# A change to a kernel

A Trainium2 kernel in Tile. Each change is traced through the code before it is run; then its result is given, and at the end why.

## The inputs

From the reference program:

~~~python
D_MODEL = 1024
BATCH = 1
SEQ = 256
DEPTH = 2
D_PLE = 256
D_POOL = 512
D_CONV = D_MODEL - D_POOL
POOL_WINDOWS = (2, 4, 8, 16)
N_POOL_GROUPS = len(POOL_WINDOWS)
POOL_GROUP_DIM = D_POOL // N_POOL_GROUPS
CONV_WIDTH = 31
D_IN_PROJ = D_POOL + 2 * D_CONV
D_FF_DENSE = 2816
N_EXPERTS = 8
TOP_K = 2
D_FF_EXPERT = 3584
N_DENSE = (DEPTH + 1) // 2
N_MOE = DEPTH // 2
DEEPNORM_ALPHA = (2.0 * DEPTH) ** 0.25
DEEPNORM_BETA = (8.0 * DEPTH) ** -0.25
LN_EPS = 1e-5
kernel_name = "hybrid_pool_conformer_moe_deepnorm"
_drawn_inputs = setup_inputs
def setup_inputs(seed: int = 0) -> dict:
    key = jax.random.key(seed)
    ks = iter(jax.random.split(key, 32))
    f32 = jnp.float32
    def nrm(shape, scale):
        return jax.random.normal(next(ks), shape, f32) * scale
    def gain(shape):
        return 1.0 + nrm(shape, 0.02)
    L = DEPTH
    return {
        "x": nrm((BATCH, SEQ, D_MODEL), 1.0),
        "p": nrm((DEPTH, BATCH, SEQ, D_PLE), 1.0),
        "w_in": nrm((L, D_MODEL, D_IN_PROJ), D_MODEL ** -0.5),
        "pool_w": nrm((L, N_POOL_GROUPS, POOL_GROUP_DIM, POOL_GROUP_DIM), POOL_GROUP_DIM ** -0.5),
        "pool_scale": gain((L, D_POOL)),
        "conv_w": nrm((L, CONV_WIDTH, D_CONV), CONV_WIDTH ** -0.5),
        "conv_b": nrm((L, D_CONV), 0.02),
        "conv_ln_g": gain((L, D_CONV)),
        "conv_ln_b": nrm((L, D_CONV), 0.02),
        "conv_pw": nrm((L, D_CONV, D_CONV), D_CONV ** -0.5),
        "w_out": nrm((L, D_MODEL, D_MODEL), DEEPNORM_BETA * D_MODEL ** -0.5),
        "ln1_g": gain((L, D_MODEL)),
        "ln1_b": nrm((L, D_MODEL), 0.02),
        "dense_w1": nrm((N_DENSE, D_MODEL, D_FF_DENSE), D_MODEL ** -0.5),
        "dense_w3": nrm((N_DENSE, D_MODEL, D_FF_DENSE), D_MODEL ** -0.5),
        "dense_w2": nrm((N_DENSE, D_FF_DENSE, D_MODEL), DEEPNORM_BETA * D_FF_DENSE ** -0.5),
        "router_w": nrm((N_MOE, D_MODEL, N_EXPERTS), D_MODEL ** -0.5),
        "exp_w1": nrm((N_MOE, N_EXPERTS, D_MODEL, D_FF_EXPERT), D_MODEL ** -0.5),
        "exp_w3": nrm((N_MOE, N_EXPERTS, D_MODEL, D_FF_EXPERT), D_MODEL ** -0.5),
        "exp_w2": nrm((N_MOE, N_EXPERTS, D_FF_EXPERT, D_MODEL), DEEPNORM_BETA * D_FF_EXPERT ** -0.5),
        "ln2_g": gain((L, D_MODEL)),
        "ln2_b": nrm((L, D_MODEL), 0.02),
        "ple_gate_w": nrm((L, D_MODEL, D_MODEL), D_MODEL ** -0.5),
        "ple_w": nrm((L, D_PLE, D_MODEL), DEEPNORM_BETA * D_PLE ** -0.5),
    }
def setup_inputs(seed=0):
    import zlib
    import numpy as np
    out = dict(_drawn_inputs(seed))
    spreads = {}
    factors = {'pool_scale': 7.327, 'conv_b': 5.899, 'conv_ln_g': 7.109, 'conv_ln_b': 8.0}
    for name, (base, spread) in spreads.items():
        noise = np.random.default_rng([zlib.crc32(name.encode()), seed]).standard_normal(out[name].shape)
        drawn = base * np.exp(spread * noise) if base else spread * noise
        out[name] = __import__('jax').numpy.asarray(drawn.astype(out[name].dtype))
    for name, factor in factors.items():
        out[name] = (out[name] * factor).astype(out[name].dtype)
    return out
~~~

## The kernel

This version passes the check below. Parts that the changes do not touch are left out, as marked.

~~~python
from contextlib import ExitStack
import numpy as np
import concourse.bass as bass
import concourse.tile as tile
from concourse import mybir
from concourse._compat import with_exitstack
F32 = mybir.dt.float32
F32R = mybir.dt.float32r
I32 = mybir.dt.int32
AF = mybir.ActivationFunctionType
ALU = mybir.AluOpType
AX = mybir.AxisListType
PSUM = bass.MemoryType.PSUM
P = 128
D = 1024
S = 256
L = 2
KD = D // P
NPOOL = 512
NCONV = 512
TAPS = 31
NG = 4
POOL_WINDOWS = (2, 4, 8, 16)
DFF = 2816
DFE = 3584
NE = 8
FE = DFE // 512
ALPHA = (2.0 * L) ** 0.25
# ... lines 29 to 105 stand in the diff
        return pacc.tile([P, 512], F32, tag="acc", name=name)
    def mmt(name):
# ... lines 108 to 133 stand in the diff
        else:
            units = [(f"e{e}_{c}", a["exp_w1"][e, c], a["exp_w3"][e, c], a["exp_w2"][e, c], 512)
                     for e in range(NE) for c in range(FE)]
        for i, (tag, w1, w3, w2, nf) in enumerate(units):
            up_items(tag, w1, w3, nf)
            if i:
                down_items(units[i - 1][0], units[i - 1][3], units[i - 1][4])
# ... lines 141 to 207 stand in the diff
            nc.vector.bn_stats(st[:, i], s_)
        mv = sm.tile([P, 2], F32, tag="mv", name="mv")
        nc.vector.bn_aggr(mv, st[:, :len(srcs)].rearrange("p a b -> p (a b)"))
        ve = sm.tile([P, 1], F32, tag="ve", name="ve")
        nc.vector.tensor_scalar_add(ve, mv[:, 1:2], EPS)
        rs = sm.tile([P, 1], F32, tag="rs", name="rs")
# ... lines 214 to 224 stand in the diff
            cs = [x[h][:, c * 512:(c + 1) * 512] for c in range(2)]
            if psums is not None:
                for c in range(2):
                    nc.vector.scalar_tensor_tensor(cs[c], cs[c], ALPHA, psums[h][c], op0=ALU.mult, op1=ALU.add)
            mu, rs = norm_scalars(cs)
            for c in range(2):
                s_ = slice(c * 512, (c + 1) * 512)
# ... lines 232 to 328 stand in the diff
        return s_
    def glu(s_, p3, nf, h, gate=None):
        g = tl(f"g{h}", [512])
        if gate is None:
            nc.vector.tensor_mul(g[:, :nf], p3[:, :nf], s_[:, :nf])
        else:
            nc.vector.scalar_tensor_tensor(g[:, :nf], p3[:, :nf], gate, s_[:, :nf], op0=ALU.mult, op1=ALU.mult)
# ... lines 336 to 379 stand in the diff
            nc.vector.tensor_copy(cc[:, h, 1:2], gate[:, h, bass.ds(e, 1)])
            nc.vector.tensor_scalar(sel[:, h], iota, cc[:, h, 0:1], None, op0=ALU.is_equal)
# ... lines 382 to 388 stand in the diff
            nc.tensor.matmul(ps[:, 0:1], sel[:, h], cc[:, h, 1:2], start=h == 0, stop=h == 1)
        gsl = tl(f"gsl{par}", [1])
        nc.vector.tensor_copy(gsl, ps[:, 0:1])
        return sel, selT, gsl
    def gather(sel, xr, par):
        xg = Split(tl(f"xH{par}", [KD, P], F32R), tl(f"xL{par}", [KD, P], F32R))
        for b in range(2):
            t = mmt("ps_xg")
            for i in range(4):
                k = b * 4 + i
                for h in range(2):
                    nc.tensor.matmul(t[:, i * P:(i + 1) * P], xr[h][:, k * P:(k + 1) * P], sel[:, h],
                                     start=h == 0, stop=h == 1)
# ... lines 402 to 410 stand in the diff
                nc.tensor.matmul(ps, selT[:, h], y.h[:, c], start=True, stop=False)
                nc.tensor.matmul(ps, selT[:, h], y.l[:, c], start=False, stop=True)
                yo = yacc[h][:, c * 512:(c + 1) * 512]
                nc.vector.tensor_add(yo, yo, ps)
# ... lines 415 to 452 stand in the diff
        gate = tl("gate", [2, NE])
        posm = tl("posm", [2, NE])
# ... lines 455 to 461 stand in the diff
                                 start=k == 0, stop=k == KD - 1)
                if not k:
                    nc.tensor.matmul(ps[:, :NE], xl, wrs[:, k, 0], start=False, stop=False)
            nc.vector.tensor_copy(lg[:, h], ps[:, NE:2 * NE])
            nc.vector.tensor_add(lg[:, h], lg[:, h], ps[:, :NE])
            lh = lg[:, h]
            rows = lh[:, :, None].to_broadcast([P, NE, NE])
            cols = lh[:, None, :].to_broadcast([P, NE, NE])
            gt = sm.tile([P, NE, NE], F32, tag="gt", name="gt")
            eq = sm.tile([P, NE, NE], F32, tag="eq", name="eq")
            nc.vector.tensor_tensor(gt, cols, rows, op=ALU.is_gt)
            nc.vector.tensor_tensor(eq, cols, rows, op=ALU.is_equal)
            nc.vector.tensor_mul(eq, eq, tie)
            nc.vector.tensor_add(gt, gt, eq)
            rank = sm.tile([P, NE], F32, tag="rank", name="rank")
            nc.vector.tensor_reduce(rank, gt, axis=AX.X, op=ALU.add)
            nc.vector.tensor_scalar(msk[:, h], rank, 2.0, None, op0=ALU.is_lt)
            mx = sm.tile([P, 8], F32, tag="mx", name="mx")
            nc.vector.max(mx, lh)
            df = sm.tile([P, 2], F32, tag="df", name="df")
            nc.vector.tensor_sub(df[:, 0:1], mx[:, 0:1], mx[:, 1:2])
            nc.vector.tensor_sub(df[:, 1:2], mx[:, 1:2], mx[:, 0:1])
            gp = sm.tile([P, 2], F32, tag="gp", name="gp")
            nc.scalar.activation(gp, df, AF.Sigmoid)
            o1 = sm.tile([P, NE], F32, tag="o1", name="o1")
            nc.vector.tensor_scalar(o1, rank, 0.0, gp[:, 0:1], op0=ALU.is_equal, op1=ALU.mult)
            nc.vector.tensor_scalar(gate[:, h], rank, 1.0, gp[:, 1:2], op0=ALU.is_equal, op1=ALU.mult)
            nc.vector.tensor_add(gate[:, h], gate[:, h], o1)
        ps = mmt("ps_pos")
        nc.tensor.matmul(ps[:, 0:NE], ltri, msk[:, 0], start=True, stop=True)
        nc.tensor.matmul(ps[:, NE:2 * NE], ones, msk[:, 0], start=True, stop=False, skip_group_check=True)
        nc.tensor.matmul(ps[:, NE:2 * NE], ltri, msk[:, 1], start=False, stop=True, skip_group_check=True)
        nc.tensor.matmul(ps[:, 2 * NE:3 * NE], ones, msk[:, 0], start=True, stop=False, skip_group_check=True)
        nc.tensor.matmul(ps[:, 2 * NE:3 * NE], ones, msk[:, 1], start=False, stop=True, skip_group_check=True)
        off = sm.tile([P, 2, NE], F32, tag="off", name="off")
        nc.vector.tensor_scalar(off, msk, -512.0, 512.0, op0=ALU.mult, op1=ALU.add)
        nc.vector.tensor_add(posm.rearrange("p h e -> p (h e)"), off.rearrange("p h e -> p (h e)"), ps[:, 0:2 * NE])
        cmax = sm.tile([P, 1], F32, tag="cmax", name="cmax")
# ... lines 500 to 506 stand in the diff
        cnt = nc.values_load(ci[0:1, 0:1], min_val=0, max_val=S)
# ... lines 508 to 513 stand in the diff
            xg = gather(sel, xr, e % 2)
            accs = [acc("y") for _ in range(2)]
# ... lines 516 to 525 stand in the diff
                prev = (e, c, accs, selT, hidden(g, 512, par))
        finish(*prev, yacc)
        xT2 = new_xT()
# ... lines 529 to 586 stand in the diff
def rows(w, r):
    K, N = w.shape
    return np.ascontiguousarray(w.reshape(K // r, r // P, P, N).transpose(0, 2, 1, 3)).reshape(K // r, P, (r // P) * N)
def part(v):
    v = v.reshape(*v.shape[:-1], v.shape[-1] // P, P)
# ... lines 592 to 607 stand in the diff
    for l in range(L):
        vec[:, l, V_CW:V_CW + 124] = part(i["conv_w"][l]).transpose(0, 2, 1).reshape(P, 124)
        for at, name in ((V_CB, "conv_b"), (V_PS, "pool_scale")):
            vec[:, l, at:at + 4] = part(i[name][l])
    o["vec"] = vec
    for name in ("ln1_g", "ln1_b", "ln2_g", "ln2_b", "conv_ln_g", "conv_ln_b"):
        o[name] = i[name]
    nch = ND
    for name in ("dense_w1", "dense_w3"):
        w = np.zeros((nch, P, 4096), np.float32)
        for c, (f0, nf) in enumerate(DENSE_CHUNKS):
            w[c, :, :KD * nf] = cols(i[name][0][:, f0:f0 + nf], nf)[0]
        o[name] = w
    w = np.zeros((nch, P, 4096), np.float32)
    for c, (f0, nf) in enumerate(DENSE_CHUNKS):
        w[c, :, :nf // P * D] = rows(i["dense_w2"][0][f0:f0 + nf], nf)[0]
    o["dense_w2"] = w
    o["router"] = i["router_w"][0].reshape(KD, P, NE).transpose(1, 0, 2)
    for name in ("exp_w1", "exp_w3"):
        o[name] = np.stack([cols(i[name][0, e], 512) for e in range(NE)])
    o["exp_w2"] = np.stack([rows(i["exp_w2"][0, e], 512) for e in range(NE)])
    return o
def kernel(**inputs):
    import concourse.bacc as bacc
    from concourse.bass_utils import run_bass_kernel_spmd
    nc = bacc.Bacc("TRN2", target_bir_lowering=False, num_devices=1)
    arrays, aps = {}, {}
    for name, v in layout(inputs).items():
        v = np.ascontiguousarray(v)
        arrays[f"in_{name}"] = v
        aps[name] = nc.dram_tensor(f"in_{name}", v.shape, mybir.dt.from_np(v.dtype), kind="ExternalInput").ap()
    out = nc.dram_tensor("out_0", (S, D), F32, kind="ExternalOutput").ap()
# ... lines 640 to 642 left out
    return r.results[0]["out_0"].reshape(1, S, D)
~~~

## The check

Each version is built for the chip and then run in the instruction-level simulator with its race detector on. The run must end, and the outputs must be finite and agree with the reference within bounds. A version can fail by a data race, a semaphore race, a deadlock, NaN or inf, wrong values, a read of memory that it has not written, or a refusal by the build. The simulator fills memory that was never written with NaN and refuses most reads of bytes that still belong to an earlier tile. Tile gives a tile its slot at its first write; tiles of one tag take their slots in the order in which the code first writes them, while other ready work may be reordered; a deadlock over slots is found when the kernel is built.

## Change 1, to the kernel above

~~~diff
--- before.py
+++ after.py
@@ -29,77 +29,77 @@
 EPS = 1e-5
 DENSE_CHUNKS = [(c * 512, min(512, DFF - c * 512)) for c in range((DFF + 511) // 512)]
 ND = len(DENSE_CHUNKS)
-WB = 7
-HB = 4
+SLOTS = 14
+HL_PRE, HL_MOE = 4, 2
+DIRECT = ("wg1", "wv1", "wu", "plw", "wo0", "pw", "ple")
 V_CW, V_CB, V_PS = 0, 124, 128
 NV = 132
-C_ID, C_MW, C_LT, C_ONE, C_IOTA, C_TIE = 0, 128, 128 + 4 * 384, 128 + 1536 + 128, 128 + 1536 + 256, 128 + 1536 + 384
+C_ID, C_LT, C_ONE, C_IOTA, C_TIE = 0, 128, 256, 384, 512
 NC_ = C_TIE + 64
 class Weights:
-    def __init__(self, nc, wp, hp):
-        self.nc, self.wp, self.hp = nc, wp, hp
-        self.items, self.parts, self.names = [], [], {}
-        self.loaded = self.made = self.freed = 0
-    def add(self, name, src, n, shapes, split=True):
-        self.items.append((src, n))
-        at = 0
-        ids = []
-        for k, w in shapes:
-            ids.append(len(self.parts))
-            self.parts.append(dict(item=len(self.items) - 1, at=at, k=k, w=w, split=split))
-            at += k * w
-        self.names.setdefault(name, []).extend(ids)
-    def _load(self, upto):
+    def __init__(self, nc, pool):
+        self.nc, self.pool = nc, pool
+        self.items, self.names = [], {}
+        self.loaded = self.made = 0
+        self.hl, self.cap = HL_PRE, 0
+    def add(self, name, src, k, n):
+        self.names.setdefault(name, []).append(len(self.items))
+        self.items.append(dict(src=src, k=k, n=n, direct=name[:-1] in DIRECT, done=False))
+    def slot(self, n, dt=F32):
+        return self.pool.tile([P, 2048], dt, tag="w", name="w")[:, :n]
+    def load(self, upto, pieces=1):
         while self.loaded < min(upto, len(self.items)):
-            src, n = self.items[self.loaded]
-            t = self.wp.tile([P, 2048], F32, tag="w", name="w")
-            self.nc.sync.dma_start(t[:, :n], src)
-            self.items[self.loaded] = t
+            it = self.items[self.loaded]
+            n = it["k"] * it["n"]
+            it["w"] = self.slot(n)
+            for i in range(pieces):
+                s = slice(i * n // pieces, (i + 1) * n // pieces)
+                self.nc.sync.dma_start(it["w"][:, s], it["src"][:, s])
             self.loaded += 1
-    def _advance(self):
+    def live(self, direct):
+        return sum(1 for it in self.items[:self.made] if it["direct"] == direct and not it["done"])
+    def advance(self, least):
         nc = self.nc
-        while self.made < len(self.parts):
-            q = self.parts[self.made]
-            split_live = sum(1 for r in self.parts[self.freed:self.made] if r["split"])
-            if q["split"] and split_live >= HB:
+        while self.made < len(self.items):
+            it = self.items[self.made]
+            if self.made > least and (self.made >= self.cap or not it["direct"] and self.live(False) >= self.hl):
                 break
-            self._load(q["item"] + 1)
-            w = self.items[q["item"]][:, q["at"]:q["at"] + q["k"] * q["w"]]
-            v = lambda t: t.rearrange("p (k n) -> p k n", k=q["k"])
-            if q["split"]:
-                n = q["k"] * q["w"]
-                h = self.hp.tile([P, 1024], F32R, tag="wh", name="wh")[:, :n]
-                nc.scalar.copy(h, w)
-                l = self.hp.tile([P, 1024], F32R, tag="wl", name="wl")[:, :n]
-                nc.vector.tensor_sub(l, w, h.bitcast(F32))
-                q["H"], q["L"] = v(h), v(l)
+            assert it["direct"] or self.live(False) < self.hl
+            self.load(self.made + 1)
+            k, n = it["k"], it["n"]
+            v = lambda t: t.rearrange("p (k n) -> p k n", k=k)
+            if it["direct"]:
+                it["F"] = v(it["w"])
             else:
-                q["F"] = v(w)
+                h, l = self.slot(k * n, F32R), self.slot(k * n, F32R)
+                for i in range(2):
+                    s = slice(i * k * n // 2, (i + 1) * k * n // 2)
+                    nc.scalar.copy(h[:, s], it["w"][:, s])
+                    nc.vector.tensor_sub(l[:, s], it["w"][:, s], h[:, s].bitcast(F32))
+                it["H"], it["L"] = v(h), v(l)
             self.made += 1
-        live = [r["item"] for r in self.parts[self.freed:self.made] if not r["split"]]
-        nxt = self.parts[self.made]["item"] if self.made < len(self.parts) else len(self.items)
-        self._load(min(live + [nxt]) + WB)
+        self.load(self.made + SLOTS - 2 * self.hl - self.live(True))
+    def allow(self, name):
+        self.cap = max(self.cap, self.names[name][-1] + 1)
     def get(self, i):
-        if i >= self.made:
-            self._advance()
-        assert i < self.made and i >= self.freed, (i, self.made, self.freed)
-        return self.parts[i]
+        self.advance(i)
+        return self.items[i]
+    def one(self, name):
+        return self.names[name][0], self.get(self.names[name][0])["F"]
     def done(self, i):
-        assert i == self.freed, (i, self.freed)
-        self.freed = i + 1
+        self.items[i]["done"] = True
 class Split:
-    def __init__(self, h, l):
-        self.h, self.l = h, l
+    def __init__(self, h, l, f=None):
+        self.h, self.l, self.f = h, l, f
     def __getitem__(self, key):
-        return self.h[key], self.l[key]
+        return Split(*(None if t is None else t[key] for t in (self.h, self.l, self.f)))
 @with_exitstack
 def trunk(ctx: ExitStack, tc: tile.TileContext, a: dict, out: bass.AP):
     nc = tc.nc
     cp = ctx.enter_context(tc.tile_pool(name="cp", bufs=1))
-    wp = ctx.enter_context(tc.tile_pool(name="wp", bufs=WB))
-    hp = ctx.enter_context(tc.tile_pool(name="hp", bufs=HB))
+    wp = ctx.enter_context(tc.tile_pool(name="wp", bufs=SLOTS))
     ap = ctx.enter_context(tc.tile_pool(name="ap", bufs=1))
-    sm = ctx.enter_context(tc.tile_pool(name="sm", bufs=4))
+    sm = ctx.enter_context(tc.tile_pool(name="sm", bufs=2))
     pacc = ctx.enter_context(tc.tile_pool(name="pacc", bufs=4, space=PSUM))
     pmm = ctx.enter_context(tc.tile_pool(name="pmm", bufs=4, space=PSUM))
     def acc(name):
@@ -108,26 +108,28 @@
         return pmm.tile([P, 512], F32, tag="mm", name=name)
     def tl(tag, shape, dt=F32):
         return ap.tile([P] + shape, dt, tag=tag, name=tag)
-    W = Weights(nc, wp, hp)
+    W = Weights(nc, wp)
     for l in range(L):
-        for n, i in (("wg", 0), ("wv", 1), ("wu", 2)):
-            for k in range(2):
-                W.add(f"{n}{l}", a["w_in"][l, i, :, k * 2048:(k + 1) * 2048], 2048, [(2, 512)] * 2)
-        W.add(f"plw{l}", a["w_small"][l, :, 2048:2560], 512, [(4, P)], split=False)
-        W.add(f"ple{l}", a["ple_w"][l], 2048, [(2, 1024)], split=False)
-        for c in range(2):
-            W.add(f"wo0{l}", a["w_out"][l, c, :, 0:2048], 2048, [(2, 512)] * 2)
-        W.add(f"pw{l}", a["w_small"][l, :, 0:2048], 2048, [(4, 512)], split=False)
-        for c in range(2):
-            W.add(f"wo1{l}", a["w_out"][l, c, :, 2048:4096], 2048, [(2, 512)] * 2)
+        for b in range(2):
+            W.add(f"wg{b}{l}", a["w_gv"][l, 0, b], KD, 256)
+            W.add(f"wv{b}{l}", a["w_gv"][l, 1, b], KD, 256)
+        for k in range(2):
+            W.add(f"wu{l}", a["w_u"][l, :, k * 2048:(k + 1) * 2048], 4, 512)
+        W.add(f"plw{l}", a["w_small"][l, :, 2048:2560], 4, P)
+        for c in range(2):
+            W.add(f"wo0{l}", a["w_out"][l, c, :, 0:2048], 4, 512)
+        for c in range(2):
+            W.add(f"ple{l}", a["ple_w"][l, c], 2, 512)
+        W.add(f"pw{l}", a["w_small"][l, :, 0:2048], 4, 512)
+        for c in range(2):
+            W.add(f"wo1{l}", a["w_out"][l, c, :, 2048:4096], 4, 512)
         def up_items(tag, w1, w3, nf):
             for t, src in (("w1", w1), ("w3", w3)):
-                n = KD * nf
-                for b in range(0, n, 2048):
-                    W.add(f"{t}{tag}", src[:, b:b + 2048], 2048, [(1024 // nf, nf)] * 2)
+                for b in range(0, KD * nf, 2048):
+                    W.add(f"{t}{tag}", src[:, b:b + 2048], 2048 // nf, nf)
         def down_items(tag, w2, nf):
             for b in range(0, nf // P * D, 2048):
-                W.add(f"w2{tag}", w2[:, b:b + 2048], 2048, [(1, D)] * 2)
+                W.add(f"w2{tag}", w2[:, b:b + 2048], 2, D)
         if l % 2 == 0:
             units = [(f"d{c}", a["dense_w1"][c], a["dense_w3"][c], a["dense_w2"][c], nf)
                      for c, (f0, nf) in enumerate(DENSE_CHUNKS)]
@@ -141,67 +143,74 @@
         down_items(units[-1][0], units[-1][3], units[-1][4])
         for c in range(2):
             for b in range(2):
-                W.add(f"gate{l}", a["ple_gate_w"][l, c, :, b * 2048:(b + 1) * 2048], 2048, [(2, 512)] * 2)
-    xf = tl("cat0", [2, KD * P])
-    xf = [xf[:, h].rearrange("p (k t) -> p k t", k=KD) for h in range(2)]
-    nc.sync.dma_start(xf[0], a["xT"][0])
-    W._load(1)
-    nc.sync.dma_start(xf[1], a["xT"][1])
+                W.add(f"gate{c}{l}", a["ple_gate_w"][l, c, :, b * 2048:(b + 1) * 2048], 4, 512)
+    def half(t, h):
+        return t[:, :, h * P:(h + 1) * P]
+    xF = tl("xF", [2, KD, P])
+    nc.sync.dma_start(xF[:, 0], a["xT"][0])
+    W.load(1, 2)
+    nc.sync.dma_start(xF[:, 1], a["xT"][1])
+    W.load(2, 2)
     con = cp.tile([P, NC_], F32, name="con")
-    nc.gpsimd.dma_start(con, a["con"])
+    nc.sync.dma_start(con, a["con"])
     vec = cp.tile([P, L, NV], F32, name="vec")
-    nc.gpsimd.dma_start(vec, a["vec"])
+    nc.sync.dma_start(vec, a["vec"])
+    W.load(6)
     xr = [tl(f"xr{h}", [D]) for h in range(2)]
-    for h in range(2):
-        nc.gpsimd.dma_start(xr[h], a["x"][h])
     ident = con[:, C_ID:C_ID + P]
-    mw = con[:, C_MW:C_MW + 1536].rearrange("p (g t) -> p g t", g=NG)
     ltri = con[:, C_LT:C_LT + P]
     ones = con[:, C_ONE:C_ONE + P]
     iota = con[:, C_IOTA:C_IOTA + P]
     tie = con[:, C_TIE:C_TIE + 64].rearrange("p (e f) -> p e f", e=NE)
     neghalf = cp.tile([P, 1], F32, name="neghalf")
     nc.vector.memset(neghalf, -0.5)
-    def split_into(dst, src, scale=None):
-        h, l = dst
-        if scale is None:
-            nc.scalar.copy(h, src)
-            nc.vector.tensor_sub(l, src, h.bitcast(F32))
-        else:
-            nc.scalar.activation(h, src, AF.Copy, scale=scale)
-            nc.vector.scalar_tensor_tensor(l, src, scale, h.bitcast(F32), op0=ALU.mult, op1=ALU.subtract)
-    def new_xT():
-        return [Split(tl(f"xH{h}", [KD, P], F32R), tl(f"xL{h}", [KD, P], F32R)) for h in range(2)]
+    def split_into(dst, src):
+        nc.scalar.copy(dst.h, src)
+        nc.vector.tensor_sub(dst.l, src, dst.h.bitcast(F32))
+        if dst.f is not None:
+            nc.scalar.copy(dst.f, src)
+    def new_xT(f=None):
+        return [Split(tl(f"xH{h}", [KD, P], F32R), tl(f"xL{h}", [KD, P], F32R), None if f is None else f[:, h])
+                for h in range(2)]
     def bank(t, n):
         return t[:, :n * P].rearrange("p (i t) -> p i t", i=n)
+    def transposes(src, n):
+        t = mmt("tr")
+        for i in range(n):
+            nc.tensor.transpose(t[:, i * P:(i + 1) * P], src[:, i * P:(i + 1) * P], ident)
+        return bank(t, n)
     def to_xT(dst, src, c):
-        t = mmt("tr")
-        for i in range(4):
-            nc.tensor.transpose(t[:, i * P:(i + 1) * P], src[:, c * 512 + i * P:c * 512 + (i + 1) * P], ident)
-        split_into(dst[:, 4 * c:4 * c + 4, :], bank(t, 4))
-    def mm3(ps, xs, ws, start, stop):
-        xh, xl = xs
-        wh, wl = ws
-        nc.tensor.matmul(ps, xh, wh, start=start, stop=False)
-        nc.tensor.matmul(ps, xh, wl, start=False, stop=False)
-        nc.tensor.matmul(ps, xl, wh, start=False, stop=stop)
-    def proj(name, pss, xs, nk=KD, k0=0, byhalf=False, first=True, last=True):
+        split_into(dst[:, 4 * c:4 * c + 4, :], transposes(src[:, c * 512:(c + 1) * 512], 4))
+    def mm(ps, x, it, cols, start, stop):
+        if it["direct"]:
+            nc.tensor.matmul(ps, x.f, it["F"][cols], start=start, stop=stop)
+        else:
+            wh, wl = it["H"][cols], it["L"][cols]
+            nc.tensor.matmul(ps, x.h, wh, start=start, stop=False)
+            nc.tensor.matmul(ps, x.h, wl, start=False, stop=False)
+            nc.tensor.matmul(ps, x.l, wh, start=False, stop=stop)
+    ALL = slice(None)
+    def proj(ids, ps, x, k0=0, first=True, last=True):
+        at = k0
+        for n, i in enumerate(ids):
+            it = W.get(i)
+            for j in range(it["k"]):
+                mm(ps[:, :it["n"]], x[:, at, :], it, (ALL, j), first and n == 0 and j == 0,
+                   last and n == len(ids) - 1 and j == it["k"] - 1)
+                at += 1
+    def both(name, pss, xs, k0=0, byhalf=False, first=True, last=True):
         ids = W.names[name]
-        order = [(i, h) for h in range(len(xs)) for i in range(len(ids))] if byhalf else \
-                [(i, h) for i in range(len(ids)) for h in range(len(xs))]
-        per = W.parts[ids[0]]["k"]
-        n = W.parts[ids[0]]["w"]
-        ncb = len(ids) * per // nk
-        for i, h in order:
-            q = W.get(ids[i])
-            c, kk = divmod(i * per, nk)
-            for j in range(per):
-                k = kk + j
-                ps = pss[h] if ncb == 1 else pss[h][c]
-                mm3(ps[:, :n], xs[h][:, k0 + k, :], (q["H"][:, j], q["L"][:, j]),
-                    first and k == 0, last and k == nk - 1)
-            if h == len(xs) - 1:
-                W.done(ids[i])
+        if byhalf:
+            for ps, x in zip(pss, xs):
+                proj(ids, ps, x, k0, first, last)
+        else:
+            at = k0
+            for n, i in enumerate(ids):
+                for ps, x in zip(pss, xs):
+                    proj([i], ps, x, at, first and n == 0, last and n == len(ids) - 1)
+                at += W.items[i]["k"]
+        for i in ids:
+            W.done(i)
     def norm_scalars(srcs):
         st = sm.tile([P, 2, 6], F32, tag="st", name="st")
         for i, s_ in enumerate(srcs):
@@ -214,11 +223,12 @@
         nc.gpsimd.tensor_tensor(rs, ve, neghalf, op=ALU.pow)
         return mv[:, 0:1], rs
     def gains(l, name, n, tag):
-        g = tl(f"{tag}g", [n])
-        nc.gpsimd.dma_start(g, a[name + "_g"][l:l + 1, :].to_broadcast([P, n]))
-        b = tl(f"{tag}b", [n])
-        nc.gpsimd.dma_start(b, a[name + "_b"][l:l + 1, :].to_broadcast([P, n]))
-        return g, b
+        r = []
+        for s in "gb":
+            t = tl(f"{tag}{s}", [n])
+            nc.gpsimd.dma_start(t, a[f"{name}_{s}"][l:l + 1, :].to_broadcast([P, n]))
+            r.append(t)
+        return r
     def residual_norm(gb, x, psums, xT):
         g, b = gb
         for h in range(2):
@@ -232,97 +242,117 @@
                 nc.vector.scalar_tensor_tensor(cs[c], cs[c], mu, g[:, s_], op0=ALU.subtract, op1=ALU.mult)
                 nc.vector.scalar_tensor_tensor(cs[c], cs[c], rs, b[:, s_], op0=ALU.mult, op1=ALU.add)
                 to_xT(xT[h], x[h], c)
+    def embedding(l, ple, pT, c):
+        i = W.names[f"ple{l}"][c]
+        w = W.get(i)["F"]
+        for h in range(2):
+            ps = mmt("ps_ple")
+            for k in range(2):
+                nc.tensor.matmul(ps, pT[:, k, h * P:(h + 1) * P], w[:, k, :], start=k == 0, stop=k == 1)
+            nc.scalar.copy(ple[h][:, c * 512:(c + 1) * 512], ps)
+        W.done(i)
     def mixer(l, xT, xr):
-        cgb = gains(l, "conv_ln", NCONV, "c")
-        gb = gains(l, "ln1", D, "n")
+        W.allow(f"wu{l}")
+        vT = []
+        for ct in range(4):
+            vT.append(tl(f"m{ct}", [32 + S]))
+            nc.gpsimd.memset(vT[ct][:, 0:32], 0.0)
+        mw = []
+        for i, s in enumerate("gb"):
+            mw.append(tl(f"n{s}", [2, 384]))
+            nc.gpsimd.dma_start(mw[i], a["mw"][i])
         pT = tl("pT", [2, S])
         nc.gpsimd.dma_start(pT, a["pT"][l])
-        ps = [mmt("ps_g") for h in range(2)]
-        proj(f"wg{l}", ps, xT, byhalf=True)
-        sig = []
-        for h in range(2):
-            sig.append(tl(f"s{h}", [512]))
-            nc.scalar.activation(sig[h], ps[h], AF.Sigmoid)
-        vT = tl("vT", [4, 32 + S])
-        nc.gpsimd.memset(vT[:, :, 0:32], 0.0)
-        ps = [mmt("ps_v") for h in range(2)]
-        proj(f"wv{l}", ps, xT)
-        for h in range(2):
-            nc.vector.tensor_mul(sig[h], ps[h], sig[h])
-            t = mmt("tr")
-            for i in range(4):
-                nc.tensor.transpose(t[:, i * P:(i + 1) * P], sig[h][:, i * P:(i + 1) * P], ident)
-            nc.scalar.copy(vT[:, :, 32 + h * P:32 + (h + 1) * P], bank(t, 4))
-        u = []
-        ps = [mmt("ps_u") for h in range(2)]
-        proj(f"wu{l}", ps, xT)
-        for h in range(2):
-            u.append(tl(f"g{h}", [512]))
-            nc.scalar.copy(u[h], ps[h])
-        cat = Split(tl("cat0", [KD, S], F32R), tl("cat1", [KD, S], F32R))
-        dT = tl("dT", [NG, S])
-        i = W.names[f"plw{l}"][0]
-        plw = W.get(i)["F"]
-        for g in range(NG):
-            ps = mmt("ps_d")
-            nc.tensor.matmul(ps[:, :S], u[0][:, g * P:(g + 1) * P], mw[:, g, 0:S], start=True, stop=False)
-            nc.tensor.matmul(ps[:, P:S], u[1][:, g * P:(g + 1) * P], mw[:, g, S:S + P], start=False, stop=True)
-            nc.scalar.copy(dT[:, g, :], ps[:, :S])
-            ps2 = mmt("ps_y")
-            nc.tensor.matmul(ps2[:, :S], plw[:, g, :], dT[:, g, :], start=True, stop=True)
-            split_into(cat[:, g, :], ps2[:, :S], scale=vec[:, l, V_PS + g:V_PS + g + 1])
-        W.done(i)
-        ple = [tl(f"ple{h}", [D]) for h in range(2)]
-        i = W.names[f"ple{l}"][0]
-        wple = W.get(i)["F"]
-        for h in range(2):
-            for c in range(2):
-                ps = mmt("ps_ple")
-                for k in range(2):
-                    nc.tensor.matmul(ps, pT[:, k, h * P:(h + 1) * P], wple[:, k, c * 512:(c + 1) * 512],
-                                     start=k == 0, stop=k == 1)
-                nc.scalar.copy(ple[h][:, c * 512:(c + 1) * 512], ps)
-        W.done(i)
-        mix = [[acc("ps_o") for c in range(2)] for h in range(2)]
-        cats = [Split(cat.h[:, :, h * P:(h + 1) * P], cat.l[:, :, h * P:(h + 1) * P]) for h in range(2)]
+        cgb = gains(l, "conv_ln", NCONV, "c")
+        if l == 0:
+            for h in range(2):
+                nc.gpsimd.dma_start(xr[h], a["x"][h])
+        v = [tl(f"s{h}", [512]) for h in range(2)]
         yc = tl("yc", [4, S])
-        for ct in range(4):
+        def conv(ct):
             for t in range(TAPS):
                 w1 = vec[:, l, V_CW + ct * TAPS + t:V_CW + ct * TAPS + t + 1]
-                src = vT[:, ct, 2 + t:2 + t + S]
+                src = vT[ct][:, 2 + t:2 + t + S]
                 if t == 0:
                     nc.vector.tensor_scalar(yc[:, ct], src, w1, vec[:, l, V_CB + ct:V_CB + ct + 1],
                                             op0=ALU.mult, op1=ALU.add)
                 else:
                     nc.vector.scalar_tensor_tensor(yc[:, ct], src, w1, yc[:, ct], op0=ALU.mult, op1=ALU.add)
-        proj(f"wo0{l}", mix, cats, nk=4, last=False)
-        ipw = W.names[f"pw{l}"][0]
-        pw = W.get(ipw)["F"]
+        for b in range(2):
+            for h in range(2):
+                pg, pv = acc("ps_g"), acc("ps_v")
+                proj(W.names[f"wg{b}{l}"], pg, xT[h])
+                vb = v[h][:, b * 256:(b + 1) * 256]
+                nc.scalar.activation(vb, pg[:, :256], AF.Sigmoid)
+                proj(W.names[f"wv{b}{l}"], pv, xT[h])
+                nc.vector.tensor_mul(vb, pv[:, :256], vb)
+                t = transposes(vb, 2)
+                for i in range(2):
+                    nc.scalar.copy(vT[2 * b + i][:, 32 + h * P:32 + (h + 1) * P], t[:, i])
+            for n in ("wg", "wv"):
+                W.done(W.names[f"{n}{b}{l}"][0])
+            conv(b)
+        conv(2)
+        conv(3)
+        u = [tl(f"g{h}", [512]) for h in range(2)]
+        ps = [acc("ps_u") for h in range(2)]
+        both(f"wu{l}", ps, xT)
+        for h in range(2):
+            nc.scalar.copy(u[h], ps[h])
+        catP = tl("cat", [NG, S])
+        i, plw = W.one(f"plw{l}")
+        for g in range(NG):
+            m = mw[g // 2][:, g % 2]
+            ps = mmt("ps_d")
+            nc.tensor.matmul(ps[:, :S], u[0][:, g * P:(g + 1) * P], m[:, 0:S], start=True, stop=False)
+            nc.tensor.matmul(ps[:, P:S], u[1][:, g * P:(g + 1) * P], m[:, S:S + P], start=False, stop=True)
+            nc.scalar.copy(catP[:, g, :], ps[:, :S])
+        for g in range(NG):
+            ps = mmt("ps_y")
+            nc.tensor.matmul(ps[:, :S], plw[:, g, :], catP[:, g, :], start=True, stop=True)
+            nc.scalar.activation(catP[:, g, :], ps[:, :S], AF.Copy, scale=vec[:, l, V_PS + g:V_PS + g + 1])
+        W.done(i)
+        gb = gains(l, "ln1", D, "n")
+        mix = [[acc("ps_o") for c in range(2)] for h in range(2)]
+        for c in range(2):
+            i = W.names[f"wo0{l}"][c]
+            for h in range(2):
+                proj([i], mix[h][c], Split(None, None, half(catP, h)), last=False)
+            W.done(i)
+        ple = [tl(f"ple{h}", [D]) for h in range(2)]
+        if l == 0:
+            for c in range(2):
+                embedding(l, ple, pT, c)
+        W.allow(f"wo1{l}")
+        ipw, pw = W.one(f"pw{l}")
+        catC = [Split(tl(f"gH{h}", [4, P], F32R), tl(f"gL{h}", [4, P], F32R)) for h in range(2)]
         for h in range(2):
             t = mmt("ps_t")
             for ct in range(4):
                 nc.tensor.transpose(t[:, ct * P:(ct + 1) * P], yc[:, ct, h * P:(h + 1) * P], ident)
             mu, rs = norm_scalars([t])
-            yn = tl(f"s{h}", [512])
+            yn = v[h]
             nc.vector.scalar_tensor_tensor(yn, t, mu, cgb[0], op0=ALU.subtract, op1=ALU.mult)
             nc.vector.scalar_tensor_tensor(yn, yn, rs, cgb[1], op0=ALU.mult, op1=ALU.add)
             nc.scalar.activation(yn, yn, AF.Silu)
-            t = mmt("tr")
-            for i in range(4):
-                nc.tensor.transpose(t[:, i * P:(i + 1) * P], yn[:, i * P:(i + 1) * P], ident)
             sT = tl(f"g{h}", [4, P])
-            nc.vector.tensor_copy(sT, bank(t, 4))
+            nc.scalar.copy(sT, transposes(yn, 4))
             ps = mmt("ps_pw")
             for m in range(4):
                 for k in range(4):
                     nc.tensor.matmul(ps[:, m * P:(m + 1) * P], pw[:, k, m * P:(m + 1) * P], sT[:, k],
                                      start=k == 0, stop=k == 3)
-            split_into(cats[h][:, 4:8, :], bank(ps, 4))
+            split_into(catC[h], bank(ps, 4))
+            for c in range(2):
+                proj([W.names[f"wo1{l}"][c]], mix[h][c], catC[h], first=False)
         W.done(ipw)
-        proj(f"wo1{l}", mix, cats, nk=4, k0=4, byhalf=True, first=False)
+        for i in W.names[f"wo1{l}"]:
+            W.done(i)
         xT1 = new_xT()
+        if l % 2 == 0:
+            W.allow("w3d0")
         residual_norm(gb, xr, mix, xT1)
-        return xT1, ple
+        return xT1, ple, pT
     def silu(p1, nf, h):
         s_ = tl(f"s{h}", [512])
         nc.scalar.activation(s_[:, :nf], p1[:, :nf], AF.Silu)
@@ -336,44 +366,59 @@
         return g
     def hidden(g, nf, h):
         n = nf // P
-        t = mmt("tr")
-        for i in range(n):
-            nc.tensor.transpose(t[:, i * P:(i + 1) * P], g[:, i * P:(i + 1) * P], ident)
         gT = Split(tl(f"gH{h}", [4, P], F32R), tl(f"gL{h}", [4, P], F32R))
-        split_into(gT[:, :n, :], bank(t, n))
+        split_into(gT[:, :n, :], transposes(g, n))
         return gT
-    def down(tag, accs, gTs, first, last, byhalf=False):
-        ids = W.names["w2" + tag]
-        order = [(j, h) for h in range(len(gTs)) for j in range(len(ids))] if byhalf else \
-                [(j, h) for j in range(len(ids)) for h in range(len(gTs))]
-        for j, h in order:
-            q = W.get(ids[j])
-            for c in range(2):
-                cs = slice(c * 512, (c + 1) * 512)
-                mm3(accs[h][c], gTs[h][:, j, :], (q["H"][:, 0, cs], q["L"][:, 0, cs]),
-                    first and j == 0, last and j == len(ids) - 1)
-            if h == len(gTs) - 1:
-                W.done(ids[j])
+    def down(ids, accs, gT, first, last):
+        for n, i in enumerate(ids):
+            it = W.get(i)
+            for j in range(2):
+                for c in range(2):
+                    mm(accs[c], gT[:, 2 * n + j, :], it, (ALL, j, slice(c * 512, (c + 1) * 512)),
+                       first and n == 0 and j == 0, last and n == len(ids) - 1 and j == 1)
     def dense(l, xT, xr):
         gb = gains(l, "ln2", D, "n")
         accs = [[acc("f") for _ in range(2)] for _ in range(2)]
+        W.allow(f"gate1{l}")
         prev = None
         for c, (f0, nf) in enumerate(DENSE_CHUNKS):
-            p1 = [mmt("p1") for h in range(2)]
-            proj(f"w1d{c}", p1, xT, byhalf=c == 0)
-            ss = [silu(p1[h], nf, h) for h in range(2)]
-            p3 = [mmt("p3") for h in range(2)]
-            proj(f"w3d{c}", p3, xT)
-            gs = [glu(ss[h], p3[h], nf, h) for h in range(2)]
-            if prev is not None:
-                down(f"d{c - 1}", accs, prev, c == 1, False)
-            prev = [hidden(gs[h], nf, h) for h in range(2)]
-        down(f"d{ND - 1}", accs, prev, False, True, byhalf=True)
+            if c == 0:
+                p1, p3, gs = [None] * 2, [None] * 2, [None] * 2
+                for h in range(2):
+                    p1[h], p3[h] = mmt("p1"), mmt("p3")
+                    proj(W.names["w1d0"], p1[h], xT[h])
+                    s_ = silu(p1[h], nf, h)
+                    proj(W.names["w3d0"], p3[h], xT[h])
+                    gs[h] = glu(s_, p3[h], nf, h)
+                for n in ("w1d0", "w3d0"):
+                    for i in W.names[n]:
+                        W.done(i)
+            else:
+                p1 = [mmt("p1") for h in range(2)]
+                both(f"w1d{c}", p1, xT)
+                ss = [silu(p1[h], nf, h) for h in range(2)]
+                p3 = [mmt("p3") for h in range(2)]
+                both(f"w3d{c}", p3, xT)
+                gs = [glu(ss[h], p3[h], nf, h) for h in range(2)]
+                if c < ND - 1:
+                    ids = W.names[f"w2d{c - 1}"]
+                    for n, i in enumerate(ids):
+                        for h in range(2):
+                            down([i], accs[h], prev[h][:, 2 * n:2 * n + 2, :], c == 1 and n == 0, False)
+                        W.done(i)
+            if c < ND - 1:
+                prev = [hidden(gs[h], nf, h) for h in range(2)]
+        ids = [W.names[f"w2d{ND - 2}"], W.names[f"w2d{ND - 1}"]]
+        for h in range(2):
+            down(ids[0], accs[h], prev[h], False, False)
+            down(ids[1], accs[h], hidden(gs[h], nf, h), False, True)
+        for i in ids[0] + ids[1]:
+            W.done(i)
         xT2 = new_xT()
         residual_norm(gb, xr, accs, xT2)
         return xT2
     def select(e, posm, gate, base, par):
-        sel = tl(f"sel{par}", [2, P])
+        sel = tl(f"m{par}", [2, P])
         cc = tl(f"cc{par}", [2, 2])
         for h in range(2):
             nc.vector.tensor_scalar_add(cc[:, h, 0:1], posm[:, h, bass.ds(e, 1)], -float(base))
@@ -382,7 +427,7 @@
         ps = mmt("ps_sel")
         for h in range(2):
             nc.tensor.transpose(ps[:, h * P:(h + 1) * P], sel[:, h], ident)
-        selT = tl(f"selT{par}", [2, P], F32R)
+        selT = tl(f"m{2 + par}", [2, P], F32R)
         nc.scalar.copy(selT, bank(ps, 2))
         ps = mmt("ps_gsl")
         for h in range(2):
@@ -402,9 +447,9 @@
             split_into(xg[:, b * 4:b * 4 + 4, :], bank(t, 4))
         return xg
     def scatter(selT, accs, yacc):
-        y = Split(tl("yH", [2, 512], F32R), tl("yL", [2, 512], F32R))
-        for c in range(2):
-            split_into(y[:, c], accs[c])
+        y = Split(tl("cat", [2, 512], F32R), tl("yc", [2, 512], F32R))
+        for c in range(2):
+            split_into(y[:, c, :], accs[c])
         for h in range(2):
             for c in range(2):
                 ps = mmt("ps_sc")
@@ -415,38 +460,38 @@
     def extra(e, posm, gate, xr, yacc):
         sel, selT, gsl = select(e, posm, gate, P, 0)
         xg = gather(sel, xr, 0)
-        xf = tl("cat1x", [KD, P]) if False else None
         accs = [acc("y") for _ in range(2)]
-        def part(name, c, lo):
-            t = tl("dT" if lo % 2048 else "yc", [1024])
-            nc.sync.dma_start(t, a[name][bass.ds(e, 1), c, :, lo:lo + 1024].rearrange("o p f -> (o p) f"))
-            return split_part(t)
-        def split_part(t):
-            h = hp.tile([P, 1024], F32R, tag="wh", name="wh")
-            l = hp.tile([P, 1024], F32R, tag="wl", name="wl")
-            split_into((h, l), t)
-            return h.rearrange("p (k n) -> p k n", k=2), l.rearrange("p (k n) -> p k n", k=2)
+        def item(name, c, b, k):
+            w = W.slot(2048)
+            nc.sync.dma_start(w, a[name][bass.ds(e, 1), c, :, b * 2048:(b + 1) * 2048].rearrange("o p f -> (o p) f"))
+            s = Split(W.slot(2048, F32R), W.slot(2048, F32R))
+            split_into(s, w)
+            v = lambda t: t.rearrange("p (k n) -> p k n", k=k)
+            return dict(direct=False, H=v(s.h), L=v(s.l))
         for c in range(FE):
             pp = []
             for name in ("exp_w1", "exp_w3"):
                 ps = mmt("po")
-                for i in range(4):
-                    wh, wl = part(name, c, i * 1024)
-                    for j in range(2):
-                        k = i * 2 + j
-                        mm3(ps, xg[:, k, :], (wh[:, j], wl[:, j]), k == 0, k == KD - 1)
+                for b in range(2):
+                    it = item(name, c, b, 4)
+                    for j in range(4):
+                        k = b * 4 + j
+                        mm(ps, xg[:, k, :], it, (ALL, j), k == 0, k == KD - 1)
                 pp.append(ps)
             gT = hidden(glu(silu(pp[0], 512, 0), pp[1], 512, 0, gsl), 512, 0)
-            for j in range(4):
-                wh, wl = part("exp_w2", c, j * 1024)
-                for n in range(2):
-                    mm3(accs[n], gT[:, j, :], (wh[:, n], wl[:, n]), c == 0 and j == 0, c == FE - 1 and j == 3)
+            for b in range(2):
+                it = item("exp_w2", c, b, 2)
+                for j in range(2):
+                    for n in range(2):
+                        mm(accs[n], gT[:, 2 * b + j, :], it, (ALL, j, slice(n * 512, (n + 1) * 512)),
+                           c == 0 and b == 0 and j == 0, c == FE - 1 and b == 1 and j == 1)
         scatter(selT, accs, yacc)
-    def moe(l, xT, xr):
+    def moe(l, xT, xr, ple, pT):
+        W.hl = HL_MOE
         wr = tl("wr", [KD, NE])
         nc.gpsimd.dma_start(wr, a["router"])
         wrs = tl("wrs", [KD, 2, NE], F32R)
-        split_into((wrs[:, :, 0], wrs[:, :, 1]), wr)
+        split_into(Split(wrs[:, :, 0], wrs[:, :, 1]), wr)
         gb = gains(l, "ln2", D, "n")
         lg = tl("lg", [2, NE])
         msk = tl("msk", [2, NE])
@@ -455,7 +500,7 @@
         for h in range(2):
             ps = mmt("ps_r")
             for k in range(KD):
-                xh, xl = xT[h][:, k, :]
+                xh, xl = xT[h].h[:, k, :], xT[h].l[:, k, :]
                 if k:
                     nc.tensor.matmul(ps[:, :NE], xl, wrs[:, k, 0], start=False, stop=False)
                 nc.tensor.matmul(ps[:, :2 * NE], xh, wrs[:, k].rearrange("p a e -> p (a e)"),
@@ -500,7 +545,7 @@
         nc.vector.tensor_reduce(cmax, ps[:, 2 * NE:3 * NE], axis=AX.X, op=ALU.max)
         ci = sm.tile([P, 1], I32, tag="ci", name="ci")
         nc.vector.tensor_copy(ci, cmax)
-        yacc2 = tl("cat0", [2, D])
+        yacc2 = tl("xF", [2, D])
         yacc = [yacc2[:, h] for h in range(2)]
         for h in range(2):
             nc.vector.tensor_scalar_mul(yacc[h], xr[h], ALPHA)
@@ -508,6 +553,9 @@
         with tc.If(cnt > P):
             with tc.For_i(0, NE, 1) as e:
                 extra(e, posm, gate, xr, yacc)
+        for c in range(2):
+            embedding(l, ple, pT, c)
+        W.cap = len(W.items)
         prev = None
         for e in range(NE):
             sel, selT, gsl = select(e, posm, gate, 0, e % 2)
@@ -516,10 +564,10 @@
             for c in range(FE):
                 par = c % 2
                 p1 = mmt("p1")
-                proj(f"w1e{e}_{c}", [p1], [xg])
+                both(f"w1e{e}_{c}", [p1], [xg])
                 s_ = silu(p1, 512, par)
                 p3 = mmt("p3")
-                proj(f"w3e{e}_{c}", [p3], [xg])
+                both(f"w3e{e}_{c}", [p3], [xg])
                 g = glu(s_, p3, 512, par, gsl)
                 if prev is not None:
                     finish(*prev, yacc)
@@ -529,58 +577,58 @@
         residual_norm(gb, yacc, None, xT2)
         return xT2, yacc
     def finish(e, c, accs, selT, gT, yacc):
-        down(f"e{e}_{c}", [accs], [gT], c == 0, c == FE - 1)
+        ids = W.names[f"w2e{e}_{c}"]
+        for n, i in enumerate(ids):
+            down([i], accs, gT[:, 2 * n:2 * n + 2, :], c == 0 and n == 0, c == FE - 1 and n == 1)
+            W.done(i)
         if c == FE - 1:
             scatter(selT, accs, yacc)
     def embed_gate(l, xT, xr, ple, last):
-        pss = [[acc("ps_gate") for c in range(2)] for h in range(2)]
-        proj(f"gate{l}", pss, xT, byhalf=True) if False else None
-        ids = W.names[f"gate{l}"]
-        for h in range(2):
-            pass
-        xTn = None if last else new_xT()
-        half = len(ids) // 2
-        for c in range(2):
-            W.names["_g"] = ids[c * half:(c + 1) * half]
-            proj("_g", [pss[h][c] for h in range(2)], xT, byhalf=True)
+        xTn = None if last else new_xT(tl("xF", [2, KD, P]))
+        W.allow(f"gate1{l}" if last else f"wv0{l + 1}")
+        for c in range(2):
+            cs = slice(c * 512, (c + 1) * 512)
+            pss = [acc("ps_gate") for h in range(2)]
+            both(f"gate{c}{l}", pss, xT, byhalf=True)
             for h in range(2):
-                cs = slice(c * 512, (c + 1) * 512)
                 sg = tl(f"s{h}", [512])
-                nc.scalar.activation(sg, pss[h][c], AF.Sigmoid)
+                nc.scalar.activation(sg, pss[h], AF.Sigmoid)
                 nc.vector.tensor_mul(sg, sg, ple[h][:, cs])
-                xo = tl(f"xr{h}", [D]) if False else xr[h]
-                nc.vector.tensor_add(xo[:, cs], sg, xr[h][:, cs])
+                nc.vector.tensor_add(xr[h][:, cs], sg, xr[h][:, cs])
                 if last:
-                    nc.sync.dma_start(out[h * P:(h + 1) * P, cs], xo[:, cs])
+                    nc.sync.dma_start(out[h * P:(h + 1) * P, cs], xr[h][:, cs])
         if not last:
             for h in range(2):
                 for c in range(2):
                     to_xT(xTn[h], xr[h], c)
         return xTn
-    xT = new_xT()
+    W.allow("wv00")
+    xT = new_xT(xF)
     for h in range(2):
-        split_into(xT[h][:, :, :], xf[h])
+        s = Split(xT[h].h, xT[h].l)
+        split_into(s, xF[:, h])
     for l in range(L):
-        xT, ple = mixer(l, xT, xr)
+        xT, ple, pT = mixer(l, xT, xr)
         if l % 2 == 0:
             xT = dense(l, xT, xr)
         else:
-            xT, xr = moe(l, xT, xr)
+            xT, xr = moe(l, xT, xr, ple, pT)
         xT = embed_gate(l, xT, xr, ple, l == L - 1)
 def constants():
     con = np.zeros((P, NC_), np.float32)
     con[:, C_ID:C_ID + P] = np.eye(P)
     s = np.arange(S)[:, None]
     t = np.arange(S)[None, :]
-    for g, w in enumerate(POOL_WINDOWS):
-        m = np.where((t - s >= 0) & (t - s < w), 1.0 / np.minimum(t + 1, w), 0.0) - (t == s)
-        con[:, C_MW + g * 384:C_MW + g * 384 + S] = m[:P]
-        con[:, C_MW + g * 384 + S:C_MW + (g + 1) * 384] = m[P:, P:]
     con[:, C_LT:C_LT + P] = s[:P] < t[:, :P]
     con[:, C_ONE:C_ONE + P] = 1.0
     con[:, C_IOTA:C_IOTA + P] = np.arange(P)
     con[:, C_TIE:] = (np.arange(NE)[None, :] < np.arange(NE)[:, None]).reshape(1, 64)
-    return con
+    mw = np.zeros((NG, P, 384), np.float32)
+    for g, w in enumerate(POOL_WINDOWS):
+        m = np.where((t - s >= 0) & (t - s < w), 1.0 / np.minimum(t + 1, w), 0.0) - (t == s)
+        mw[g, :, :S] = m[:P]
+        mw[g, :, S:] = m[P:, P:]
+    return con, mw.reshape(2, 2, P, 384).transpose(0, 2, 1, 3)
 def cols(w, n):
     K, N = w.shape
     return np.ascontiguousarray(w.reshape(K // P, P, N // n, n).transpose(2, 1, 0, 3)).reshape(N // n, P, (K // P) * n)
@@ -592,16 +640,17 @@
     return np.moveaxis(v, -1, 0)
 def layout(i):
     i = {k: np.asarray(v) for k, v in i.items()}
-    o = {"con": constants()}
+    o = dict(zip(("con", "mw"), constants()))
     x = i["x"][0]
     o["x"] = x.reshape(2, P, D)
     o["xT"] = x.reshape(2, P, KD, P).transpose(0, 3, 2, 1).reshape(2, P, KD, P)
     o["pT"] = np.stack([i["p"][l, 0].T.reshape(2, P, S).transpose(1, 0, 2) for l in range(L)])
     w_in = i["w_in"]
-    o["w_in"] = np.stack([np.stack([cols(w_in[l][:, b:b + 512], 512)[0] for b in (1024, 512, 0)]) for l in range(L)])
+    o["w_gv"] = np.stack([np.stack([cols(w_in[l][:, b:b + 512], 256) for b in (1024, 512)]) for l in range(L)])
+    o["w_u"] = np.stack([cols(w_in[l][:, :512], 512)[0] for l in range(L)])
     o["w_small"] = np.stack([np.concatenate([cols(i["conv_pw"][l], 512)[0],
                                              i["pool_w"][l].transpose(1, 0, 2).reshape(P, 512)], 1) for l in range(L)])
-    o["ple_w"] = np.stack([cols(i["ple_w"][l], D)[0] for l in range(L)])
+    o["ple_w"] = np.stack([cols(i["ple_w"][l], 512) for l in range(L)])
     o["w_out"] = np.stack([cols(i["w_out"][l], 512) for l in range(L)])
     o["ple_gate_w"] = np.stack([cols(i["ple_gate_w"][l], 512) for l in range(L)])
     vec = np.zeros((P, L, NV), np.float32)
~~~

### Trace

1. Hunks in order.
- Constants, `Weights`: one pool `wp`, tag "w", `SLOTS = 14` tiles of [P, 2048]; raw, H and L share it; `DIRECT` items stay fp32; `cap`, `hl` gate the splitting.
- Pools: `hp` removed, `sm` bufs 4 to 2.
- Item list: wg/wv in 256-column halves, `gate{c}{l}`.
- Loads: new tag `xF`; `mm`, `proj`, `both`; `Split.f`.
- `gains`, `embedding`, `mixer`: tags m0..m3 (vT), ng/nb (mw), cat, gH/gL (catC); pg/pv/ps_u move to pool `pacc`.
- `dense`: new order of `down` and `hidden`.
- `select`, `scatter`, `extra`, `moe`: tags m*, cat, yc, xF reused; `extra` takes `W.slot` inside the loop.
- `embed_gate`, main loop, `constants`, `layout`.

2. DIRECT names. `name[:-1]`: "wg10" gives "wg1", "wv1l" gives "wv1", "wul", "plwl", "wo0l", "pwl", "plel" are direct; "wg0l", "wv0l", "wo1l" are split. Direct wg1/wv1/wu read `x.f`: layer 0 `new_xT(xF)`, layer 1 `new_xT(tl("xF", ...))` filled by `split_into`'s `nc.scalar.copy(dst.f, src)` for both h and c. wo0 gets `Split(None, None, half(catP, h))`. Split items (wg0, wv0, wo1, w1, w3, w2, gate) read only h and l. Each operand has a writer.

3. Item indices, layer 0: 0 wg00, 1 wv00, 2 wg10, 3 wv10, 4-5 wu, 6 plw, 7-8 wo0, 9-10 ple, 11 pw, 12-13 wo1, 14-15 w1d0, 16-17 w3d0, then 18-19 w1d1, 20-21 w3d1, 22-23 w2d0. Use order: ple (9, 10) after wo0, pw after ple. This matches.

4. Slots, mixer 0, hl=4. cap=6 at first `get(0)`: items 0, 1 split, 2-5 direct, made=6. `load(6+14-8-4=8)`: raw 0..7 = 8, plus 4 H/L = 12; raw 0, 1 free after the split. After done(0,1), `get(2)`: live direct 4, limit 8. After 2, 3 done, `get(4)`: limit 10. General bound: raw ahead ≤ 6 − live direct, live direct, and 2·hl H/L: total 14. When a split is made, its raw is among the loaded, and live(False) < 4 leaves two slots once done items release. The bound meets 14 exactly, with no excess.

5. Do the releases wait on later work? An item is marked done after all its readers are written, so a new write waits only on earlier-traced matmuls and splits. Those matmuls need evacuations traced earlier too. The assert: dense c=0 uses 14-17 live together (4): `W.allow("w3d0")` sets cap 18; wo1 (12, 13) done before; `get(14)` makes 14..17 with live 0..3 <4. Last chunk: ids w2d4 (2 items), w2d5 (nf=256: 2·1024/2048 = 1 item): 3 live. w1d5: 8·256=2048, one item, k=8. `down(ids[1])` reads gT 0..1, `hidden` wrote n=2. Assert holds.

6. Tag gH/gL at the last dense chunk. bufs=1: `prev[h]` (chunk 4) is read by `down(ids[0])` before `hidden(gs[h])` takes the tag. For 1≤c<5 `down` reads `prev` before the new `hidden`. `gs` of chunk 5 sits in g{h}; chunk 4's was consumed by `hidden`. Start flag `c == 1 and n == 0`; w2d0..3 in the loop (c=1..4), w2d4 and w2d5 after. All six chunks summed.

7. Layer 1 and the live ple items. In layer 1 `embedding` is deferred to `moe`, so ple items (direct) are made on the way to pw and stay live. `W.one("pw1")`: cap through wo1; makes ple, ple, pw, wo1, wo1; load limit made+6−3. After `done(ipw)` no further `get` until `moe`. Last `get(wo1[1])`: limit made+6−3 = 3 raw expert items loaded. Held at the `If`: 2 ple + 3 raw = 5; wo1 H/L released. `extra` takes 3 slots per item from the remaining 9. It fits. The body runs only if a count exceeds 128; mean count is 256·2/8 = 64.

8. MoE with hl=2: raw ahead 10 − live direct, H/L 4: 14. In `embedding`, cap is still at wo1, `get(i)` with made > least and made ≥ cap breaks; load limit made+10−2, then −1. Item order w1(u), w3(u), w2(u−1) against use: e0c0: w1, w3; c1: w1, w3, finish(c0). `both` with 2 ids marks done only after both: `get` first id makes up to live 2, exactly the pair, because the previous name is all done. In `finish`, done(first w2) then `get(second)` makes the next w1's first item (live 2). Then `get(w1 first)` live 1, makes second. Done both; assert never meets live 2 at a forced item. Gate items in pairs likewise. `W.hl` stays 2 to the end.

9. Tag xF lifetimes. Layer 1 xF tile is last read by `both("wu1")`; `yacc2 = tl("xF", [2, D])` is first written in `moe`, later. Same 8 KiB. Layer 0 xF is released before `embed_gate` writes the next. In the last layer no xTn. Clear.

10. Tags ng/nb. mw written at mixer start, read in `ps_d`; `gains(l, "ln1", D, "n")` now comes after. In layer 1 the prior tile is ln2 gains, read by `residual_norm` earlier. The gpsimd DMAs wait only on earlier-traced reads. `mw[g // 2][:, g % 2]`: host array reshape(2,2,P,384) transposed to [2,P,2,384]; matches g.

11. `ps_d` accumulation is unchanged: first matmul `start=True` writes 0:256, second adds on P:S. `catP` in place: `ps_y` reads catP[:, g], the activation rewrites it after; Tile orders WAR. Scale AP with `AF.Copy` was in the removed `split_into`; it now writes fp32 SBUF from PSUM on ScalarE, a legal pair.

12. Conv timing. `conv(b)` after block b: block 0 writes vT[0], vT[1] for both h; conv(0) needs vT[0]. After b=1 all four are written; conv(1), (2), (3). Columns 0:32 memset, reads 2..288 of 288. Channels: block b covers 256b..256b+255, ct 2b+i. `cols(..., 256)` gives [2,P,2048], k=8, n=256. Consistent.

13. PSUM. pacc 4 slots: pg, pv pairs rotate, ps_u ×2, then four `mix` live; all earlier ones evacuated. Mixed fp32 (wo0, start) and f32r (wo1, stop) matmuls accumulate into one fp32 bank; one start per bank. Dense c=0: p1, p3 per h, transposes after `glu`: ≤4 mm. MoE accs and gate pss are as many as before or fewer.

14. `sm` bufs=2. `mv`, `rs` are consumed within each h; router tiles within each h. `ci` single. No third live tile.

15. Tags m0..m3 in MoE: sel{par}, selT{par}; selT of expert e is read by `scatter` during e+1's c=0, parity differs. `xg` tags xH0/xH1 replace xT after the router reads. pT1 stays live until `embedding`; ple{h} written there, read in `embed_gate`. xr layer 0 is DMAed in `mixer` before `residual_norm`.

16. SBUF per partition, KiB: wp 112; xF 8, xr 8, xH/xL 16, ng/nb 8, cg/cb 4, m 4.5, pT 2, s 4, g 4, yc 4, cat 4, ple 8, gH/gL 8, wr/wrs 0.75, small ~0.5: ap ≈ 84; con 2.25, vec 1.03; sm ~1.5. Total ≈ 201, against the ≈208 KiB usable stated in the Trainium skill, SBUF — State Buffer. About 7 KiB spare.

17. Numerics: direct fp32 matmuls replace three-term splits; `embedding` ple_w [2,P,1024], k=2, n=512, columns c. Same values.

18. Weighing. No fault follows from the printed lines. The tightest point is the 14-slot budget, closed by `self.load(self.made + SLOTS - 2 * self.hl - self.live(True))`, and the slots taken inside the `If` loop with five held outside. Residual risk is a slot deadlock at build. The forecast is a pass.

Verdict before the run: it passes the check (chance of passing: 66 in 100).

### Result

The version deadlocked.

~~~text
DeadlockException: Deadlock detected!
Tile w_3104 (needed by I-3046, BassTileConditionalBlock from kernel.py::553) is waiting for a slot of tag 'w' (without tag= or offset=, a tile's tag is its name) of pool 'wp' (bufs=14); only 5 of that tag's slots are held (by w_2626, w_2647, w_2721, w_2723, w_2725), but this control-flow block can't start until as many are free as its body uses.
Tile cc1_6996 (needed by I-6997, InstTensorScalarPtr from kernel.py::424) is waiting for a slot of tag 'cc1' (without tag= or offset=, a tile's tag is its name) of pool 'ap' (bufs=1); all of that tag's slots are held by cc1_4974.
If the tiles on a line above must be live at the same time, raise bufs= for their tag or give some of them another tag.
  line 689, in kernel: with tile.TileContext(nc) as tc:
~~~

## Trying a fix

The message says that the conditional block I-3046 cannot start: it needs free slots of tag 'w' for its body, w_3104 among them, while 5 of 14 are held. Those five match two layer-1 ple items, read after the `If`, and three raw expert items prefetched by `self.load(...)`. That leaves 9. In `extra`, each `item` calls `W.slot` three times, six times per chunk over seven chunks: 126 tiles, so the body's demand exceeds 9, likely all 14. The setting-off line is `w = W.slot(2048)` with its `Split(W.slot...)`. The cc1_6996 line likely only follows from the blocked code. With these five held, a repair must bound the body's slots to 9. Reusing a few tiles there keeps the deferred embedding and the prefetch; no other printed block body takes 'w' slots.

~~~diff
--- before.py
+++ after.py
@@ -462,8 +462,8 @@
         xg = gather(sel, xr, 0)
         accs = [acc("y") for _ in range(2)]
+        ring = [(W.slot(2048), Split(W.slot(2048, F32R), W.slot(2048, F32R))) for _ in range(2)]
         def item(name, c, b, k):
-            w = W.slot(2048)
+            w, s = ring[b]
             nc.sync.dma_start(w, a[name][bass.ds(e, 1), c, :, b * 2048:(b + 1) * 2048].rearrange("o p f -> (o p) f"))
-            s = Split(W.slot(2048, F32R), W.slot(2048, F32R))
             split_into(s, w)
             v = lambda t: t.rearrange("p (k n) -> p k n", k=k)
~~~

The body now owns two sets of three tiles, six slots, and 5 + 6 = 11 fits in 14. Each set is rewritten by every second item; Tile orders the new DMA and splits behind the earlier reads, so values stay the same. SBUF is unchanged. The risk is a second fault hidden by the deadlock, such as the exact 14-slot budget after the block, or the fp32 and f32r matmuls sharing one accumulation. The slot arithmetic outweighs it. Chance of passing: 76 in 100.

The patched version passed the check.

The run confirms that bounding the body of `extra` to two rewritten sets lets the block start, while the number of slots that the unpatched body asked for is not in the message and is still only inferred; nothing was run on a chip. The patch cures the fault for the check and keeps both the deferred `embedding` and the prefetch. With two sets, a third item must wait for the first item's readers. No other printed body needs mending.

## Why change 1 failed

The deciding rule comes from the build's message: a control-flow block cannot start until as many slots of a tag are free as its body uses.

The earlier kernel held 'w' tiles across the block too, but its body took only "dT", "yc", "wh" and "wl" for the weights, none of them held there.

On a chip. The build stops while the instructions are being ordered, so no program exists and nothing reaches a chip.

The trace in hindsight. Step 7 went wrong. It counted the held slots correctly, then closed with "`extra` takes 3 slots per item from the remaining 9. It fits." That assumed, unchecked, that a body takes and releases slots item by item like straight-line code. "The body runs only if a count exceeds 128" does not help, since slots are assigned at build time.

The printed code showed the conflict. `W.slot` inside `extra` shares its tag with tiles that are written before `tc.If` and read after it, and the change itself moved layer 1's `embedding(l, ple, pT, c)` below the block. Step 18 named the slots inside the block as a risk but still forecast a pass.

The patched version passes with the 14-slot budget of steps 4 and 8 unchanged.

To carry over. When a change makes the body of a `tc.If` or `tc.For_i` allocate from a pool tag, list the tiles of that tag written before the block and read inside it or after it. Where the body itself reads none of those tiles, compare the free slots with what the whole body allocates of that tag, counted up to its `bufs`, not with what one item needs at a time. Tiles allocated once in the body and rewritten there count once.
